# A change to a kernel

A Trainium2 kernel in Tile. Each change is traced through the code before it is run; then its result is given, and at the end why.

## The inputs

From the reference program:

~~~python
D_MODEL = 1024
BATCH = 1
SEQ = 1024
DEPTH = 1
DEC_BATCH = 8
DEC_SEQ = 16
PAST_LEN = 1024
CHUNK = 64
Q_BLOCK = 128
HG_HEADS = 4
HG_DK = 128
HG_DV = 128
MLA_HEADS = 4
MLA_NOPE = 128
MLA_ROPE = 64
MLA_V = 128
Q_LORA = 384
KV_LORA = 256
ROPE_THETA = 10000.0
MLA_SCALE = (MLA_NOPE + MLA_ROPE) ** -0.5
MIX_WIDTH = HG_HEADS * HG_DV + MLA_HEADS * MLA_V
IN_WIDTH = 2 * HG_HEADS * HG_DK + 2 * HG_HEADS * HG_DV + Q_LORA + KV_LORA + MLA_ROPE
D_FF = 2816
CONV_W = 3
EPS = 1e-6
kernel_name = 'hymba_hgrn2_mla_convglu_adaln_stream_step'
_drawn_inputs = setup_inputs
def setup_inputs(seed: int = 0) -> dict:
    key = jax.random.key(seed)
    ks = jax.random.split(key, 26)
    D = D_MODEL
    L = DEPTH
    def nrm(k, shape, scale):
        return jax.random.normal(k, shape, jnp.float32) * scale
    return {
        'x_prompt': nrm(ks[0], (BATCH, SEQ, D), 1.0),
        'x_sample': nrm(ks[1], (DEC_BATCH, DEC_SEQ, D), 1.0),
        'c_prompt': nrm(ks[2], (BATCH, D), 1.0),
        'c_sample': nrm(ks[3], (DEC_BATCH, D), 1.0),
        'cache_kv_latent': nrm(ks[4], (L, DEC_BATCH, PAST_LEN, KV_LORA), 1.0),
        'cache_k_rope': nrm(ks[5], (L, DEC_BATCH, PAST_LEN, MLA_ROPE), 1.0),
        'state_hgrn': nrm(ks[6], (L, DEC_BATCH, HG_HEADS, HG_DK, HG_DV), 0.5),
        'state_ffn_conv': nrm(ks[7], (L, DEC_BATCH, CONV_W - 1, D_FF), 1.0),
        'w_ada': nrm(ks[8], (L, D, 6 * D), 0.5 * D ** -0.5),
        'b_ada': nrm(ks[9], (L, 6 * D), 0.01),
        'norm_mix_gain': 1.0 + nrm(ks[10], (L, D), 0.02),
        'w_in': nrm(ks[11], (L, D, IN_WIDTH), D ** -0.5),
        'hg_lb_logits': nrm(ks[12], (L + 1, HG_HEADS * HG_DK), 0.1),
        'hg_norm_gain': 1.0 + nrm(ks[13], (L, HG_DV), 0.02),
        'mla_q_norm_gain': 1.0 + nrm(ks[14], (L, Q_LORA), 0.02),
        'mla_kv_norm_gain': 1.0 + nrm(ks[15], (L, KV_LORA), 0.02),
        'w_uq': nrm(ks[16], (L, Q_LORA, MLA_HEADS * (MLA_NOPE + MLA_ROPE)), Q_LORA ** -0.5),
        'w_uk': nrm(ks[17], (L, KV_LORA, MLA_HEADS, MLA_NOPE), KV_LORA ** -0.5),
        'w_uv': nrm(ks[18], (L, KV_LORA, MLA_HEADS, MLA_V), KV_LORA ** -0.5),
        'w_out': nrm(ks[19], (L, MIX_WIDTH, D), MIX_WIDTH ** -0.5),
        'norm_ffn_gain': 1.0 + nrm(ks[20], (L, D), 0.02),
        'w_up': nrm(ks[21], (L, D, 2 * D_FF), D ** -0.5),
        'conv_w': nrm(ks[22], (L, CONV_W, D_FF), CONV_W ** -0.5),
        'conv_b': nrm(ks[23], (L, D_FF), 0.01),
        'w_down': nrm(ks[24], (L, D_FF, D), D_FF ** -0.5),
        'final_norm_gain': 1.0 + nrm(ks[25], (D,), 0.02),
    }
def setup_inputs(seed=0):
    import zlib
    import numpy as np
    out = dict(_drawn_inputs(seed))
    spreads = {}
    factors = {'cache_kv_latent': 5.074,
     'cache_k_rope': 8.0,
     'norm_mix_gain': 2.996,
     'hg_norm_gain': 8.0,
     'mla_q_norm_gain': 8.0,
     'mla_kv_norm_gain': 3.011,
     'w_uq': 2.827,
     'w_uk': 3.138,
     'norm_ffn_gain': 8.876,
     'conv_b': 37.322,
     'final_norm_gain': 7.757}
    for name, (base, spread) in spreads.items():
        noise = np.random.default_rng([zlib.crc32(name.encode()), seed]).standard_normal(out[name].shape)
        drawn = base * np.exp(spread * noise) if base else spread * noise
        out[name] = __import__('jax').numpy.asarray(drawn.astype(out[name].dtype))
    for name, factor in factors.items():
        out[name] = (out[name] * factor).astype(out[name].dtype)
    return out
~~~

## The kernel

This version passes the check below. Parts that the changes do not touch are left out, as marked.

~~~python
import math
from contextlib import ExitStack
import numpy as np
import concourse.bacc as bacc
import concourse.bass as bass
import concourse.tile as tile
from concourse import mybir
from concourse.bass_utils import run_bass_kernel_spmd
F32 = mybir.dt.float32
F32R = mybir.dt.float32r
U8 = mybir.dt.uint8
AF = mybir.ActivationFunctionType
ALU = mybir.AluOpType
AX = mybir.AxisListType
P = 128
DM = 1024
SEQ = 1024
NB = 8
DS = 16
NSMP = NB * DS
T = SEQ + NSMP
PAST = 1024
HH = 4
QL = 384
KVL = 256
ROPE = 64
DFF = 2816
NFF = DFF // P
# ... lines 29 to 31 left out
KT = DM // P
TG = 384
NTG = 3
NT = T // P
EXT = 2 + SEQ + NB * (DS + 2)
# ... lines 37 to 48 left out
V_GFIN = 64
V_QG = 72
V_KVG = 75
# ... lines 52 to 72 left out
def _rope_tables():
# ... lines 74 to 77 left out
    cos = np.cos(ang.astype(np.float64)).astype(np.float32)
    sin = np.sin(ang.astype(np.float64)).astype(np.float32)
    return np.tile(cos, (4, 1)), np.concatenate([-sin, sin, -sin, sin], 0)
def layout(i):
# ... lines 82 to 90 left out
    wa = g["w_ada"][0].reshape(KT, P, 6, KT, P)
# ... lines 92 to 95 left out
    def unit(a):
        return a.reshape(a.shape[0] // P, P, a.shape[1]).transpose(1, 0, 2)
    def cols(a, o, n=P):
        return unit(a[:, o:o + n])
    kp = w[:, 2688:2752]
# ... lines 101 to 114 left out
    lat = g["cache_kv_latent"][0]
# ... lines 116 to 142 left out
OUTS = {
# ... lines 144 to 150 left out
def unlayout(o):
    y = o["y"].reshape(DM, T).T
    lat = o["lat_o"].reshape(KVL, T).T
    kpe = o["kpe_o"].T
    cv = o["cv_o"].transpose(2, 3, 1, 0).reshape(9, 2, DFF)
# ... lines 156 to 168 left out
class Layer:
    def __init__(self, tc, I, O, ctx):
        self.tc, self.nc, self.I, self.O = tc, tc.nc, I, O
        e = ctx.enter_context
        self.cp = e(tc.tile_pool(name="cp", bufs=1))
        self.wp = e(tc.tile_pool(name="wp", bufs=1))
        self.up = e(tc.tile_pool(name="up", bufs=1))
        self.pp = e(tc.tile_pool(name="pp", bufs=1, space=bass.MemoryType.PSUM))
        self.dp = e(tc.tile_pool(name="dp", bufs=1, space=bass.MemoryType.DRAM))
        self.n = 0
        self.lab = "k"
        self.bg, self.slow = [], []
    def name(self, s):
        self.n += 1
        import sys
# ... lines 184 to 190 stand in the diff
        return self.up.tile([P, n], F32, tag="t", bufs=12, name=self.name(k))
    def ps(self, tag="mm"):
        return self.pp.tile([P, 512], F32, tag=tag, bufs=4, name=self.name(tag))
# ... lines 194 to 209 stand in the diff
        nc.sync.dma_start(raw, src)
        nc.scalar.copy(hi, raw)
        (eng or nc.gpsimd).tensor_sub(lo, raw, hi.bitcast(F32))
        return hi, lo
    def w(self, shape, dt=F32):
        return self.wp.tile(list(shape), dt, tag="w", bufs=7, name=self.name("w"))
    def split(self, hi, lo, raw):
        self.nc.scalar.copy(hi, raw)
        self.nc.vector.tensor_sub(lo, raw, hi.bitcast(F32))
    def mm3(self, out, w, x, start, stop):
        mm = self.nc.tensor.matmul
        mm(out, lhsT=w[0], rhs=x[0], start=start, stop=False)
        mm(out, lhsT=w[0], rhs=x[1], start=False, stop=False)
        mm(out, lhsT=w[1], rhs=x[0], start=False, stop=stop)
    def rstd(self, r, v, l):
        nc = self.nc
        nc.scalar.activation(l, v, AF.Ln)
        nc.scalar.activation(r, l, AF.Exp, scale=-0.5)
        nc.vector.tensor_mul(l, r, r)
        nc.vector.scalar_tensor_tensor(l, v, -0.5, l, op0=ALU.mult, op1=ALU.mult)
        nc.vector.scalar_tensor_tensor(r, l, 1.5, r, op0=ALU.add, op1=ALU.mult)
    def ms(self, v, sq, n, tag="bg"):
        nc = self.nc
        w = sq.shape[-1]
        for o in range(0, w, 512):
            m = min(512, w - o)
            p = self.ps(tag)
            nc.tensor.matmul(p[:, :m], lhsT=self.ones, rhs=sq[:, o:o + m], start=True, stop=True)
            nc.vector.tensor_scalar(v[:, o:o + m], p[:, :m], 1.0 / n, EPS, op0=ALU.mult, op1=ALU.add)
    def explog(self):
        self.tc.keep_in_program_order(self.nc.scalar.preload_act_table_set("natural_log_exp_and_others"))
    def constants(self):
        nc, I = self.nc, self.I
        self.vec = self.const([P, NV])
# ... lines 244 to 260 left out
        V = self.vec
# ... lines 262 to 264 left out
        a, b = V[:, V_LB:V_LB + 4], V[:, V_LB + 4:V_LB + 8]
# ... lines 266 to 269 left out
        nc.scalar.activation(ea, ea, AF.Exp)
        nc.scalar.activation(eb, eb, AF.Exp)
        nc.vector.tensor_add(eb, ea, eb)
        nc.vector.reciprocal(eb, eb)
# ... lines 274 to 287 stand in the diff
                nc.tensor.matmul(
                    part[32 * j:32 * j + 32, :256], lhsT=self.sc[:, 4 * half + j], rhs=w[half][:, j],
# ... lines 290 to 296 stand in the diff
        for j, (m, i) in enumerate(ADA_BLOCKS[b]):
            bias = self.vec[:, V_BADA + 8 * m + i:V_BADA + 8 * m + i + 1]
            o = self.mod[:, m, i]
            r = res[:, 9 * j:9 * j + 9]
            if m in (SC1, SC2):
                g = (V_GMIX if m == SC1 else V_GFFN) + i
# ... lines 303 to 312 stand in the diff
        nc = self.nc
        n = min(hi, SEQ)
        if n > lo:
            nc.scalar.activation(t[:, lo:n], t[:, lo:n], AF.Identity, bias=self.mod[:, sh, kt, 0:1], scale=self.mod[:, sc, kt, 0:1])
        if hi > SEQ:
            v = t[:, SEQ:T].rearrange("p (b t) -> p b t", t=DS)
            nc.vector.tensor_mul(v, v, self.smod(sc, kt))
            nc.vector.tensor_add(v, v, self.smod(sh, kt))
    def front(self):
# ... lines 322 to 335 stand in the diff
        ws = [self.wload(I["w_in"][j], [P, KT, P], nc.vector) for j in range(2)]
        stats(0)
        wa = [self.ada_load(0)]
        load(1)
        wa.append(self.ada_load(1))
        load(2)
        h = [(self.u(dt=F32R, s="hh"), self.u(dt=F32R, s="hl")) for _ in range(KT)]
        banks = [self.ps("mm") for _ in range(4)] + [self.ps("bg") for _ in range(2)]
        def prep(kt, g):
            x = xs[kt]
            nc.gpsimd.tensor_mul(x[:, cs[g]], x[:, cs[g]], r[:, cs[g]])
            self.modulate(x, kt, SC1, SH1, TG * g, TG * g + TG)
            self.split(h[kt][0][:, cs[g]], h[kt][1][:, cs[g]], x[:, cs[g]])
# ... lines 349 to 362 stand in the diff
                stats(kt + 1)
            for g in (1, 2):
                if 0 <= kt - g < KT:
                    prep(kt - g, g)
                    mult(kt - g, g)
        self.h = h
        outs = []
        for i in range(2):
            o = self.u(s="po")
            for g in range(NTG):
# ... lines 373 to 382 stand in the diff
            for kt in range(KT):
                hi, lo = self.h[kt]
                self.mm3(p[:, :TG], (w[0][:, kt], w[1][:, kt]), (hi[:, c], lo[:, c]), kt == 0, kt == KT - 1)
            if scale is None:
                nc.scalar.copy(o[:, c], p[:, :TG])
            else:
                nc.scalar.mul(o[:, c], p[:, :TG], scale)
            self.step(steps)
        return o
    def vpair(self, pr, steps=3):
# ... lines 393 to 395 left out
        for j in range(NT):
            p = self.ps()
            for kt in range(KT):
                hi, lo = self.h[kt]
                c = slice(P * j, P * j + P)
                w = ws[kt // 4]
                self.mm3(p[:, :256], (hi[:, c], lo[:, c]), (w[0][:, kt % 4], w[1][:, kt % 4]), kt == 0, kt == KT - 1)
            for i in range(2):
                nc.scalar.copy(vs[i][:, j], p[:, P * i:P * i + P])
            if j % 3 == 2:
                self.step(steps)
# ... lines 407 to 436 stand in the diff
                    nc.gpsimd.tensor_copy(vw(X, 0), vw(k, 0))
                    nc.vector.tensor_mul(vw(X, 1), vw(hq, 1), vw(f, 1))
                else:
                    nc.scalar.activation(vw(X, 0), vw(Sa, 0), AF.Exp)
                    nc.scalar.activation(vw(X, 1), vw(Pa, 1), AF.Exp)
                    nc.gpsimd.tensor_mul(vw(X, 0), vw(X, 0), vw(k, 0))
                    nc.vector.tensor_mul(vw(X, 1), vw(X, 1), vw(hq, 1))
                n = ns // (2 * h)
                tf = vw(Pa, 0)[:, :, h - 1:h].to_broadcast([P, n, h])
# ... lines 446 to 450 left out
            pb = self.ps("bg")
# ... lines 452 to 466 left out
            if h == 0:
                nc.vector.tensor_mul(A, pv, mb)
            else:
                nc.vector.copy_predicated(A[:, :nt], mb, pv)
# ... lines 471 to 477 stand in the diff
        nc.scalar.activation(X[:, :, 1], half(Pa, 1), AF.Exp)
        nc.vector.tensor_mul(X[:, :, 0], X[:, :, 0], half(k, 0))
        nc.vector.tensor_mul(X[:, :, 1], X[:, :, 1], half(hq, 1))
        tf = half(Pa, 0)[:, :, 63:64].to_broadcast([P, 8, 64])
        ts = half(Pa, 1)[:, :, 63:64].to_broadcast([P, 8, 64])
        nc.vector.tensor_add(half(Sa, 0), half(Sa, 0), ts)
        nc.vector.tensor_add(half(Pa, 1), half(Pa, 1), tf)
        nc.scalar.activation(Pa, Pa, AF.Exp)
        nc.scalar.activation(Sa, Sa, AF.Exp)
        yield
        pb = self.ps("bg")
        for j in range(8):
            nc.tensor.matmul(pb[:64, 64 * j:64 * j + 64], lhsT=X[:, j, 0], rhs=X[:, j, 1], start=True, stop=True)
        nc.scalar.copy(AF_[:64, :8, 64:], pb[:64].rearrange("p (j t) -> p j t", t=64))
# ... lines 492 to 498 stand in the diff
            for j in range(m):
# ... lines 500 to 506 stand in the diff
                nc.tensor.matmul(pb[:, P * (j - o):P * (j - o) + P], lhsT=kn[:, j], rhs=v[:, j], start=True, stop=True)
            for j in range(o, o + 4):
                u = pb[:, P * (j - o):P * (j - o) + P]
                if j == 0:
                    nc.vector.tensor_copy(S[:, 0], u)
                else:
# ... lines 513 to 521 stand in the diff
            pb = self.ps("bg")
            nc.tensor.matmul(pb, lhsT=kn[:, 8], rhs=vb[:, o:o + 4], start=True, stop=True)
# ... lines 524 to 530 stand in the diff
            for j in range(o, o + m):
                c = slice(P * (j - o), P * (j - o) + P)
                nc.tensor.matmul(pb[:, c], lhsT=v[:, j], rhs=AF_[:, j], start=True, stop=j == 0)
                if 0 < j < 8:
                    nc.tensor.matmul(pb[:, c], lhsT=S[:, j - 1], rhs=hq[:, P * j:P * j + P], start=False, stop=True)
                elif j == 8:
                    for b in range(NB):
                        nc.tensor.matmul(
                            pb[:, P * (j - o) + DS * b:P * (j - o) + DS * b + DS], lhsT=s0[:, b],
                            rhs=hq[:, SEQ + DS * b:SEQ + DS * b + DS], start=False, stop=b == NB - 1,
                        )
# ... lines 542 to 548 stand in the diff
        nc.gpsimd.tensor_mul(gate, gate, ot)
        nc.vector.tensor_mul(ot, gate, r)
        nc.scalar.dma_start(self.mix[hd], ot)
        yield
    def phase_b(self):
        self.mix = [self.dp.tile([P, T], F32, name=self.name("mix")) for _ in range(8)]
        first = self.front()
        vs = [None] * HH
        for hd in range(HH):
            if hd == 0:
                hf, hg = first
            else:
                hf, hg = self.unit(3 * hd), self.unit(3 * hd + 1)
            hq = self.unit(3 * hd + 2, HSCALE)
            if hd % 2 == 0:
                vs[hd], vs[hd + 1] = self.vpair(hd // 2)
            self.drain()
# ... lines 566 to 619 stand in the diff
                self.split(hi, lo, raw)
                for i, j in enumerate(pr):
                    wq[j] = (hi[:, i], lo[:, i])
            w = wq[u]
            if u < 4:
                hi, lo = self.u([P, SEQ], F32R, s="qh"), self.u([P, SEQ], F32R, s="ql")
                self.q[u] = (hi, lo)
            else:
                raw = self.u(s="qr")
            for g in range(NTG):
# ... lines 630 to 667 stand in the diff
        for h in (2 * pr, 2 * pr + 1):
            hi, lo = self.u([P, SEQ], F32R, s="Kh"), self.u([P, SEQ], F32R, s="Kl")
            for o in (0, 512):
                p = self.ps()
                for c in range(2):
                    w = [a[:, c, P * h:P * h + P] for a in self.wuk]
                    self.mm3(p, w, [a[:, o:o + 512] for a in self.lats[c]], c == 0, c == 1)
                nc.scalar.copy(hi[:, o:o + 512], p)
                nc.vector.tensor_sub(lo[:, o:o + 512], p, hi[:, o:o + 512].bitcast(F32))
            K.append((hi, lo))
        V = []
# ... lines 679 to 693 left out
        for p, _ in pieces:
# ... lines 695 to 711 left out
    def scores(self, h, pj, K):
        nc, mm = self.nc, self.nc.tensor.matmul
        qh, ql = self.q[h]
        qs = self.qs[h]
        r0 = 64 * (h % 2)
        Ps = []
        for i in (2 * pj, 2 * pj + 1):
# ... lines 719 to 722 left out
            pt = self.w([P, SEQ])
# ... lines 724 to 738 left out
    def values(self, h, pj, Ps, V):
        nc = self.nc
        po = self.ps("bg")
        nk = 2 * pj + 2
        Ts = []
        for k in range(0, nk, 2):
            pb = self.ps("bg")
            last = k == nk - 2
            w = 384 if last else 512
            nc.tensor.transpose(pb[:, 0:128], Ps[0][:, P * k:P * k + P], self.ident)
            nc.tensor.transpose(pb[:, 128:256], Ps[1][:, P * k:P * k + P], self.ident)
# ... lines 750 to 756 stand in the diff
        for k in range(nk):
            vv = [a[:, k % 4, P * (h % 2):P * (h % 2) + P] for a in V[k // 4]]
            t = Ts[k // 2]
            if k == nk - 1:
                self.mm3(po[:, 128:256], vv, (t[:, 0, 256:384], t[:, 1, 256:384]), False, True)
            else:
                c = slice(256 * (k % 2), 256 * (k % 2) + 256)
                self.mm3(po[:, :256], vv, (t[:, 0, c], t[:, 1, c]), k == 0, False)
        o = self.s([P, 256])
        nc.scalar.copy(o, po[:, :256])
# ... lines 767 to 775 stand in the diff
                mm(p[:, P * h:P * h + P], lhsT=wk[:, h, P * c:P * c + P], rhs=self.qn_s[:, h], start=True, stop=True)
            for h in range(HH):
                nc.scalar.copy(ql[:, c, :, h], p[:, P * h:P * h + P].rearrange("p (b t) -> p b t", t=DS))
        ln = self.s([P, KVL])
        p = self.ps("bg")
# ... lines 781 to 787 stand in the diff
            lT, ln_ = [], []
            kp = self.u([P, PAST], s="kp")
            nc.sync.dma_start(kp, I["kpeT"][pr])
            for b in bs:
                a = [self.u([P, PAST], s="lT") for _ in range(2)]
                for c in range(2):
                    nc.sync.dma_start(a[c], I["latT"][b, :, c])
                lT.append(a)
            for b in bs:
                a = [self.u([P, 4, KVL], s="ln") for _ in range(2)]
# ... lines 798 to 804 stand in the diff
                    r = slice(64 * j, 64 * j + 64)
                    if o < PAST:
                        sl = slice(o, o + w)
                        k = [lT[j][c][:, sl] for c in range(2)] + [kp[r, sl]]
                    else:
                        sl = slice(DS * b, DS * b + DS)
                        k = [self.lat_s[:, c, sl] for c in range(2)] + [self.kp_s[r, sl]]
# ... lines 812 to 814 left out
            new = self.s([P, DS])
            pb = self.ps("bg")
# ... lines 817 to 820 left out
                ps.append(self.ps("bg"))
# ... lines 822 to 843 left out
                pb = self.ps("bg")
# ... lines 845 to 848 left out
            po = self.ps("bg")
            for k in range(NT):
                for j in range(2):
                    rhs = ln if k == 8 else ln_[j][k // 4][:, k % 4]
                    mm(po[64 * j:64 * j + 64, :KVL], lhsT=PT[:, k, 64 * j:64 * j + 64], rhs=rhs, start=k == 0, stop=k == NT - 1, tile_position=(0, 64 * j))
            ol = self.s([P, KVL])
            nc.scalar.copy(ol, po[:, :KVL])
            yield
            pb = self.ps("bg")
            for c in range(2):
# ... lines 859 to 881 stand in the diff
            if pr == 1:
                self.bg.append(self.sample_mla())
            for i in range(2):
                h = 2 * pr + i
                for pj in range(4):
                    Ps = self.scores(h, pj, K[i])
# ... lines 888 to 892 left out
    def mixed(self, g):
        nc = self.nc
        ms = []
        for k in range(0, KT, 3):
            n = min(3, KT - k)
            raw, hi, lo = self.u([P, 3, TG], s="mr"), self.u([P, 3, TG], F32R, s="mh"), self.u([P, 3, TG], F32R, s="ml")
# ... lines 899 to 903 left out
    def proj_out(self, g, ms):
        nc = self.nc
        c = slice(TG * g, TG * g + TG)
        acc = self.s([P, TG])
        for d in range(KT):
            w = self.wload(self.I["w_out"][d], [P, KT, P])
            p = self.ps()
            for k in range(KT):
                self.mm3(p[:, :TG], (w[0][:, k], w[1][:, k]), ms[k], k == 0, k == KT - 1)
            self.residual(self.x2[d], p, d, g, G1)
# ... lines 914 to 927 stand in the diff
        r, v = self.s([P, TG]), self.s([P, TG])
        self.ms(v, acc, DM)
        self.rstd(r, v, acc)
        for d in range(KT):
            t = self.u([P, T], s="t")
            nc.vector.tensor_mul(t[:, c], self.x2[d][:, c], r)
            self.modulate(t, d, SC2, SH2, TG * g, TG * g + TG)
# ... lines 935 to 941 stand in the diff
        self.drain()
        ms = self.mixed(2)
        self.h2 = [(self.u(dt=F32R, s="h2h"), self.u(dt=F32R, s="h2l")) for _ in range(KT)]
        for g in range(2):
            self.norm2(g, accs[g])
        self.norm2(2, self.proj_out(2, ms))
    def residual(self, x2, p, d, g, m):
        nc = self.nc
        lo = TG * g
        hi = min(lo + TG, SEQ)
        nc.vector.scalar_tensor_tensor(x2[:, lo:hi], p[:, :hi - lo], self.mod[:, m, d, 0:1], x2[:, lo:hi], op0=ALU.mult, op1=ALU.add)
        if hi - lo < TG:
            t = self.s([P, P])
            nc.vector.tensor_mul(t.rearrange("p (b t) -> p b t", t=DS), p[:, hi - lo:TG].rearrange("p (b t) -> p b t", t=DS), self.smod(m, d))
            nc.vector.tensor_add(x2[:, SEQ:], x2[:, SEQ:], t)
    def ffn(self):
        nc, I, V = self.nc, self.I, self.vec
        sin, sout = self.s([P, NFF, NB, 2]), self.s([P, NFF, 9, 2])
        nc.sync.dma_start(sin, I["st_c"])
        GR = 2
        for q in range(0, NFF, GR):
            gs = []
# ... lines 964 to 970 stand in the diff
                for g in gg:
                    p = self.ps()
                    self.gemm(p, wa[j], g)
                    lo, hi = TG * g, min(TG * g + TG, SEQ)
                    nc.scalar.copy(ext[j][:, 2 + lo:2 + hi], p[:, :hi - lo])
                    if hi - lo < TG:
                        nc.scalar.copy(self.seqs(ext[j], 2)[:, :, 2:], p[:, hi - lo:TG].rearrange("p (b t) -> p b t", t=DS))
            def conv(j):
# ... lines 979 to 985 stand in the diff
                    nc.vector.scalar_tensor_tensor(c[:, :CV], e[:, i:i + CV], w[i], c[:, :CV], op0=ALU.mult, op1=ALU.add)
                nc.scalar.activation(c[:, :CV], c[:, :CV], AF.Gelu)
            def up_v(j, gg):
                if j not in wv:
                    wv[j] = self.wload(I["w_up"][j, 1], [P, KT, P])
                for g in gg:
# ... lines 992 to 998 stand in the diff
                    lo, hi = TG * g, min(TG * g + TG, SEQ)
                    nc.vector.tensor_mul(t[:, lo:hi], c[:, lo:hi], p[:, :hi - lo])
                    if hi - lo < TG:
                        nc.vector.tensor_mul(
                            t[:, SEQ:].rearrange("p (b t) -> p b t", t=DS),
                            self.seqs(c, 2)[:, :, :DS], p[:, hi - lo:TG].rearrange("p (b t) -> p b t", t=DS))
                gh, gl = self.u(dt=F32R, s="gh"), self.u(dt=F32R, s="gl")
                self.split(gh, gl, t)
# ... lines 1007 to 1027 left out
            order = [(d, g) for g in range(NTG) for d in range(KT)] if end else [(d, g) for d in range(KT) for g in range(NTG)]
            for d, g in order:
                c = slice(TG * g, TG * g + TG)
                p = self.ps("bg")
# ... lines 1032 to 1034 left out
                if end:
                    if d == 0:
                        acc = self.s([P, TG])
# ... lines 1038 to 1043 left out
    def gemm(self, p, w, g):
        c = slice(TG * g, TG * g + TG)
        for k in range(KT):
            self.mm3(p[:, :TG], (w[0][:, k], w[1][:, k]), [a[:, c] for a in self.h2[k]], k == 0, k == KT - 1)
    def final(self, g, acc):
        nc = self.nc
        c = slice(TG * g, TG * g + TG)
        v, r = self.s([P, TG]), self.s([P, TG])
        self.ms(v, acc, DM, "mm")
# ... lines 1053 to 1059 stand in the diff
        L = Layer(tc, I, O, ctx)
        L.constants()
        L.phase_b()
        L.phase_c()
        L.phase_d()
        L.ffn()
def kernel(**inputs):
    arrays = layout(inputs)
    nc = bacc.Bacc("TRN2", target_bir_lowering=False, num_devices=1)
    I = {k: nc.dram_tensor(f"in_{k}", a.shape, mybir.dt.from_np(a.dtype), kind="ExternalInput").ap() for k, a in arrays.items()}
    O = {k: nc.dram_tensor(f"out_{k}", list(s), F32, kind="ExternalOutput").ap() for k, s in OUTS.items()}
# ... lines 1071 to 1074 left out
~~~

## The check

Each version is built for the chip and then run in the instruction-level simulator with its race detector on. The run must end, and the outputs must be finite and agree with the reference within bounds. A version can fail by a data race, a semaphore race, a deadlock, NaN or inf, wrong values, a read of memory that it has not written, or a refusal by the build. The simulator fills memory that was never written with NaN and refuses most reads of bytes that still belong to an earlier tile. Tile gives a tile its slot at its first write; tiles of one tag take their slots in the order in which the code first writes them, while other ready work may be reordered; a deadlock over slots is found when the kernel is built. The race detector takes semaphore waits and drains, with what follows from them, as order. Queue order serves between TensorE's matmuls and transposes, except in the row-tile case below; on another engine it does not order a compute instruction's write after an earlier compute instruction's read, whatever the distance. It also counts as data races, when nothing orders them, two engines on one PSUM bank and 32-partition quadrant, reads included; two matmuls from different row tiles of one tiling mode into one bank and quadrant; and two Pool instructions in which different Q7 cores both read or both write the same 16 partitions, the cores being counted from each operand's start partition. A wait on an engine's compute instruction covers its earlier compute instructions. Most reads of SBUF or PSUM bytes last written under another tensor's name are refused, padding included.

## Change 1, to the kernel above

~~~diff
--- before.py
+++ after.py
@@ -184,7 +184,9 @@
         f = sys._getframe(2).f_code.co_name
         return f"{f}_{s}{self.n}"
     def u(self, shape=(P, T), dt=F32, s="u"):
-        return self.up.tile(list(shape), dt, tag="u", bufs=36, name=self.name(s))
+        return self.up.tile(list(shape), dt, tag="u", bufs=24, name=self.name(s))
+    def b(self, shape=(P, T), dt=F32, s="b"):
+        return self.up.tile(list(shape), dt, tag="b", bufs=12, name=self.name(s))
     def s(self, shape, dt=F32):
         return self.up.tile(list(shape), dt, tag="s", bufs=5, name=self.name("s"))
     def t(self, n=1, k="t"):
@@ -194,16 +196,17 @@
     def const(self, shape, dt=F32):
         return self.cp.tile(list(shape), dt, name=self.name("c"))
     def step(self, n):
-        for q, m in ((self.bg, n), (self.slow, 1)):
-            while m > 0 and q:
-                try:
-                    next(q[0])
-                    m -= 1
-                except StopIteration:
-                    q.pop(0)
-    def drain(self):
-        while self.bg:
-            self.step(1000)
+        for _ in range(n):
+            self.advance(self.bg)
+        for _ in range(2):
+            self.advance(self.slow)
+    def advance(self, gens):
+        for g in list(gens):
+            if next(g, self) is self:
+                gens.remove(g)
+    def drain(self, gens=None):
+        while gens or (gens is None and self.bg):
+            self.advance(gens or self.bg)
     def wload(self, src, shape, eng=None):
         nc = self.nc
         raw, hi, lo = self.w(shape), self.w(shape, F32R), self.w(shape, F32R)
@@ -274,14 +277,13 @@
         self.lb, self.omlb = self.const([P, 4]), self.const([P, 4])
         nc.vector.tensor_mul(self.lb, ea, eb)
         nc.vector.tensor_scalar(self.omlb, self.lb, -1.0, 1.0, op0=ALU.mult, op1=ALU.add)
-    def ada_load(self, b):
-        w = [self.u([P, 4, 256], s="wa") for _ in range(2)]
+    def ada_load(self, b, new=None):
+        w = [(new or self.u)([P, 4, 256], s="wa") for _ in range(2)]
         for i in range(2):
             self.nc.sync.dma_start(w[i], self.I["w_ada"][b, :, 4 * i:4 * i + 4])
         return w
-    def ada(self, b, w=None):
-        nc = self.nc
-        w = w or self.ada_load(b)
+    def ada(self, b, w):
+        nc = self.nc
         part = self.ps("bg")
         for half in range(2):
             for j in range(4):
@@ -290,7 +292,8 @@
                     start=half == 0, stop=half == 1, tile_position=(0, 32 * j),
                 )
         sb = self.s([P, 256])
-        nc.vector.tensor_copy(sb, part[:, :256])
+        nc.scalar.copy(sb, part[:, :256])
+        yield
         res = self.ps("bg")
         for j in range(2):
             nc.tensor.matmul(res[:, 9 * j:9 * j + 9], lhsT=sb[:, P * j:P * j + P], rhs=self.sel, start=True, stop=True)
@@ -303,10 +306,12 @@
                 nc.vector.tensor_scalar(o, r, bias, self.vec[:, g:g + 1], op0=ALU.add, op1=ALU.mult)
             else:
                 nc.vector.tensor_scalar_add(o, r, bias)
+        yield
     def ada_rest(self):
         for b in range(8, 24):
-            self.ada(b)
+            w = self.ada_load(b, self.b)
             yield
+            yield from self.ada(b, w)
     def smod(self, m, i):
         return self.mod[:, m, i, 1:9].unsqueeze(2).to_broadcast([P, NB, DS])
     def modulate(self, t, kt, sc, sh, lo, hi):
@@ -322,14 +327,14 @@
         nc, I = self.nc, self.I
         self.lab = "fr"
         cs = [slice(TG * g, TG * g + TG) for g in range(NTG)]
-        xs = [self.u(s="x") for _ in range(KT)]
-        acc, v, r = self.u(), self.u(), self.u()
+        xs = [self.b(s="x") for _ in range(KT)]
+        acc, v, r = self.b(), self.b(), self.b()
         def load(g):
             for kt in range(KT):
                 nc.sync.dma_start(xs[kt][:, cs[g]], I["x"][kt, :, cs[g]])
         def stats(g):
             for kt in range(KT):
-                self.sumsq(acc[:, cs[g]], xs[kt][:, cs[g]], kt == 0)
+                self.sumsq(acc[:, cs[g]], xs[kt][:, cs[g]], kt == 0, nc.vector)
             self.ms(v[:, cs[g]], acc[:, cs[g]], DM, "mm")
             self.rstd(r[:, cs[g]], v[:, cs[g]], acc[:, cs[g]])
         load(0)
@@ -349,14 +354,16 @@
         def mult(kt, g):
             for i in range(2):
                 self.mm3(banks[3 * i + g][:, :TG], (ws[i][0][:, kt], ws[i][1][:, kt]), (h[kt][0][:, cs[g]], h[kt][1][:, cs[g]]), kt == 0, kt == KT - 1)
-        self.ada(0, wa[0])
+        for _ in self.ada(0, wa[0]):
+            pass
         for kt in range(KT + 2):
             if kt < KT:
                 prep(kt, 0)
             if kt + 2 < KT:
                 wa.append(self.ada_load(kt + 2))
             if kt + 1 < KT:
-                self.ada(kt + 1, wa[kt + 1])
+                for _ in self.ada(kt + 1, wa[kt + 1]):
+                    pass
             if kt < KT:
                 mult(kt, 0)
             if kt < 2:
@@ -373,10 +380,10 @@
                 nc.scalar.copy(o[:, TG * g:TG * g + TG], banks[3 * i + g][:, :TG])
             outs.append(o)
         return outs
-    def unit(self, j, scale=None, steps=3):
+    def unit(self, j, scale=None, steps=3, new=None):
         nc = self.nc
         w = self.wload(self.I["w_in"][j], [P, KT, P])
-        o = self.u(s="po")
+        o = (new or self.u)(s="po")
         for g in range(NTG):
             c = slice(TG * g, TG * g + TG)
             p = self.ps()
@@ -407,30 +414,30 @@
         return vs
     def hgrn(self, hd, hf, hg, hq, v):
         nc, I = self.nc, self.I
-        s0 = self.u([P, NB, P], s="s0")
+        s0 = self.b([P, NB, P], s="s0")
         nc.sync.dma_start(s0, I["st_h"][hd])
-        f, gate = self.u(s="f"), self.u(s="gate")
+        f, gate = self.b(s="f"), self.b(s="gate")
         nc.scalar.activation(f, hf, AF.Sigmoid)
         nc.scalar.activation(gate, hg, AF.Sigmoid)
         self.explog()
         nc.vector.tensor_scalar(f, f, self.omlb[:, hd:hd + 1], self.lb[:, hd:hd + 1], op0=ALU.mult, op1=ALU.add)
-        k = self.u(s="k")
+        k = self.b(s="k")
         nc.vector.tensor_scalar(k, f, -1.0, 1.0, op0=ALU.mult, op1=ALU.add)
         yield
-        Pa, Sa = self.u(s="Pa"), self.u(s="Sa")
+        Pa, Sa = self.b(s="Pa"), self.b(s="Sa")
         nc.scalar.activation(Pa, f, AF.Ln)
         nc.gpsimd.memset(Sa, 0.0)
         nc.vector.scalar_tensor_tensor(gate, hg, self.vec[:, V_HGG:V_HGG + 1], gate, op0=ALU.mult, op1=ALU.mult)
         yield
         A = self.s([P, NT, 32])
-        AF_ = self.u([P, NT, P], s="AF")
+        AF_ = self.b([P, NT, P], s="AF")
         nc.gpsimd.memset(AF_, 0.0)
         for li, h in enumerate(LEVELS + (32,)):
             ns = T if h <= 8 else SEQ
             if h == 0:
                 xl, xr = k, hq
             else:
-                X = self.u(s="X")
+                X = self.b(s="X")
                 def vw(a, i):
                     return a[:, :ns].rearrange("p (n two h) -> p n two h", two=2, h=h)[:, :, i]
                 if h == 1:
@@ -471,7 +478,7 @@
             yield
         for c in range(0, P, 32):
             nc.vector.tensor_copy(AF_[c:c + 32, :, c:c + 32], A[c:c + 32])
-        X = self.u([P, 8, 2, 64], s="X")
+        X = self.b([P, 8, 2, 64], s="X")
         def half(a, i):
             return a[:, :SEQ].rearrange("p (j c t) -> p j c t", c=2, t=64)[:, :, i]
         nc.scalar.activation(X[:, :, 0], half(Sa, 0), AF.Exp)
@@ -492,7 +499,7 @@
         yield
         nc.gpsimd.tensor_mul(Sa, Sa, k)
         nc.vector.tensor_mul(hq, hq, Pa)
-        kn = self.u([P, NT, P], s="kn")
+        kn = self.b([P, NT, P], s="kn")
         for o in range(0, NT, 4):
             m = min(4, NT - o)
             pb = self.ps("bg")
@@ -500,7 +507,7 @@
                 nc.tensor.transpose(pb[:, P * j:P * j + P], Sa[:, P * (o + j):P * (o + j) + P], self.ident)
             nc.scalar.copy(kn[:, o:o + m], pb[:, :P * m].rearrange("p (j t) -> p j t", t=P))
         yield
-        S = self.u([P, 8, P], s="S")
+        S = self.b([P, 8, P], s="S")
         for o in range(0, 8, 4):
             pb = self.ps("bg")
             for j in range(o, o + 4):
@@ -513,9 +520,9 @@
                     nc.vector.scalar_tensor_tensor(S[:, j], S[:, j - 1], Pa[:, P * j + P - 1:P * j + P], u, op0=ALU.mult, op1=ALU.add)
             yield
         nc.scalar.dma_start(self.O["sp_o"][hd], S[:, 7])
-        vb = self.u([P, NB, P], s="vb")
+        vb = self.b([P, NB, P], s="vb")
         nc.gpsimd.tensor_mul(vb, v[:, 8:9].to_broadcast([P, NB, P]), self.bmask.unsqueeze(2).to_broadcast([P, NB, P]))
-        sn = self.u([P, NB, P], s="sn")
+        sn = self.b([P, NB, P], s="sn")
         dec = Pa[:, SEQ:].rearrange("p (b t) -> p b t", t=DS)[:, :, DS - 1:DS].to_broadcast([P, NB, P])
         nc.gpsimd.tensor_mul(sn, s0, dec)
         for o in range(0, NB, 4):
@@ -524,7 +531,7 @@
             nc.vector.tensor_add(sn[:, o:o + 4], sn[:, o:o + 4], pb.rearrange("p (b t) -> p b t", t=P))
         nc.scalar.dma_start(self.O["ss_o"][hd], sn)
         yield
-        ot, sq = self.u(s="ot"), self.u(s="sq")
+        ot, sq = self.b(s="ot"), self.b(s="sq")
         for o in range(0, NT, 4):
             m = min(4, NT - o)
             pb = self.ps("bg")
@@ -542,7 +549,7 @@
             nc.scalar.copy(ot[:, P * o:P * (o + m)], pb[:, :P * m])
             nc.scalar.activation(sq[:, P * o:P * (o + m)], pb[:, :P * m], AF.Square)
             yield
-        vv, r = self.u(s="vv"), self.u(s="r")
+        vv, r = self.b(s="vv"), self.b(s="r")
         self.ms(vv, sq, P)
         yield
         self.rstd(r, vv, sq)
@@ -566,54 +573,96 @@
             self.bg.append(self.hgrn(hd, hf, hg, hq, vs[hd]))
             if hd == 0:
                 self.slow.append(self.ada_rest())
-    def mla_in(self):
-        nc, I, V = self.nc, self.I, self.vec
-        def normed(tiles, g, n):
-            acc, sq = self.u(s="acc"), self.u(s="sq")
-            nc.scalar.activation(acc, tiles[0], AF.Square)
-            for t in tiles[1:]:
-                nc.scalar.activation(sq, t, AF.Square)
-                nc.vector.tensor_add(acc, acc, sq)
-            v, r = self.u(s="v"), sq
-            self.ms(v, acc, n)
-            self.rstd(r, v, acc)
-            for i, t in enumerate(tiles):
-                nc.vector.scalar_tensor_tensor(t, t, V[:, g + i:g + i + 1], r, op0=ALU.mult, op1=ALU.mult)
-        def rope(t):
-            q = self.u(s="rq")
-            for i in range(4):
-                d, e = 32 * i, 32 * (i ^ 1)
-                nc.sync.dma_start(q[d:d + 32], t[e:e + 32])
-            nc.gpsimd.tensor_mul(t, t, cos)
-            nc.vector.tensor_mul(q, q, sin)
-            nc.vector.tensor_add(t, t, q)
-            return t
-        cq = [self.unit(12 + j, steps=4) for j in range(3)]
-        cos, sin = self.u(s="cos"), self.u(s="sin")
-        nc.sync.dma_start(cos, I["rope"][0])
-        nc.sync.dma_start(sin, I["rope"][1])
-        kp = self.unit(17, steps=4)
-        normed(cq, V_QG, QL)
-        cqs = []
+    def normed(self, tiles, g, n):
+        nc, V = self.nc, self.vec
+        acc, sq = self.b(s="acc"), self.b(s="sq")
+        nc.scalar.activation(acc, tiles[0], AF.Square)
+        for t in tiles[1:]:
+            nc.scalar.activation(sq, t, AF.Square)
+            nc.vector.tensor_add(acc, acc, sq)
+        yield
+        v, r = self.b(s="v"), sq
+        self.ms(v, acc, n)
+        yield
+        self.rstd(r, v, acc)
+        yield
+        for i, t in enumerate(tiles):
+            nc.vector.scalar_tensor_tensor(t, t, V[:, g + i:g + i + 1], r, op0=ALU.mult, op1=ALU.mult)
+    def rope(self, t):
+        nc = self.nc
+        q = self.b(s="rq")
+        for i in range(4):
+            d, e = 32 * i, 32 * (i ^ 1)
+            nc.sync.dma_start(q[d:d + 32], t[e:e + 32])
+        yield
+        nc.gpsimd.tensor_mul(t, t, self.cos)
+        nc.vector.tensor_mul(q, q, self.sin)
+        nc.vector.tensor_add(t, t, q)
+        yield
+    def latent_q(self, cq):
+        yield from self.normed(cq, V_QG, QL)
         for t in cq:
             hi, lo = self.u(dt=F32R, s="cqh"), self.u(dt=F32R, s="cql")
             self.split(hi, lo, t)
-            cqs.append((hi, lo))
-        lat = [self.unit(15 + j, steps=6) for j in range(2)]
-        self.smp = self.u([P, 7, P], s="smp")
+            self.cqs.append((hi, lo))
+            yield
+    def latent_kv(self, lat):
+        nc = self.nc
+        yield from self.normed(lat, V_KVG, KVL)
+        for j, t in enumerate(lat):
+            nc.scalar.dma_start(self.O["lat_o"][j], t)
+            hi, lo = self.b([P, SEQ], F32R, s="lh"), self.b([P, SEQ], F32R, s="ll")
+            self.split(hi, lo, t[:, :SEQ])
+            nc.gpsimd.tensor_copy(self.lat_s[:, j], t[:, SEQ:])
+            self.lats.append((hi, lo))
+            yield
+    def rope_k(self, kp):
+        nc = self.nc
+        yield from self.rope(kp)
+        nc.scalar.dma_start(self.O["kpe_o"], kp[:ROPE])
+        self.kph, self.kpl = self.b([P, SEQ], F32R, s="kh"), self.b([P, SEQ], F32R, s="kl")
+        self.split(self.kph, self.kpl, kp[:, :SEQ])
+        nc.gpsimd.tensor_copy(self.kp_s, kp[:, SEQ:])
+        yield
+    def rope_q(self, h, rr):
+        nc = self.nc
+        yield from self.rope(rr)
+        a, b = self.u([P, SEQ], F32R, s="qs"), self.u([P, SEQ], F32R, s="qs")
+        nc.scalar.copy(a[:64], rr[:64, :SEQ])
+        nc.vector.tensor_sub(a[64:], rr[:64, :SEQ], a[:64].bitcast(F32))
+        nc.scalar.copy(b[64:], rr[64:, :SEQ])
+        nc.vector.tensor_sub(b[:64], rr[64:, :SEQ], b[64:].bitcast(F32))
+        self.qs[h], self.qs[h + 1] = a, b
+        for j in range(2):
+            src = rr[64 * j:64 * j + 64, SEQ:].rearrange("p (b t) -> p b t", t=DS)
+            for d in range(2):
+                nc.vector.tensor_copy(self.qp_s[64 * d:64 * d + 64, :, h + j], src)
+        yield
+    def mla_in(self):
+        nc, I, V = self.nc, self.I, self.vec
+        cq = [self.unit(12 + j, steps=4) for j in range(3)]
+        kp = self.unit(17, steps=4)
+        self.drain()
+        self.smp = self.b([P, 7, P], s="smp")
         self.lat_s, self.kp_s, self.qn_s = self.smp[:, :2], self.smp[:, 2], self.smp[:, 3:]
-        kr = rope(kp)
-        nc.scalar.dma_start(self.O["kpe_o"], kr[:ROPE])
-        self.kph, self.kpl = self.u([P, SEQ], F32R, s="kh"), self.u([P, SEQ], F32R, s="kl")
-        self.split(self.kph, self.kpl, kr[:, :SEQ])
-        nc.gpsimd.tensor_copy(self.kp_s, kr[:, SEQ:])
+        self.cqs, self.lats = [], []
+        self.cos, self.sin = self.b(s="cos"), self.b(s="sin")
+        nc.sync.dma_start(self.cos, I["rope"][0])
+        nc.sync.dma_start(self.sin, I["rope"][1])
+        self.bg.append(self.latent_q(cq))
+        lat = [self.unit(15, steps=2, new=self.b)]
         self.drain()
+        self.bg.append(self.rope_k(kp))
+        lat.append(self.unit(16, steps=2, new=self.b))
+        self.drain()
+        self.bg.append(self.latent_kv(lat))
         self.q, self.qs = [None] * HH, [None] * HH
-        self.qp_s = self.u([P, NB, HH, DS], s="qps")
+        self.qp_s = self.b([P, NB, HH, DS], s="qps")
+        order = (4, 0, 1, 5, 2, 3)
         wq = {}
-        for n, u in enumerate((4, 0, 1, 5, 2, 3)):
+        for n, u in enumerate(order):
             if n % 2 == 0:
-                pr = (4, 0, 1, 5, 2, 3)[n:n + 2]
+                pr = order[n:n + 2]
                 raw, hi, lo = self.w([P, 2, 3, P]), self.w([P, 2, 3, P], F32R), self.w([P, 2, 3, P], F32R)
                 for i, j in enumerate(pr):
                     nc.sync.dma_start(raw[:, i], I["w_uq"][:, j])
@@ -630,38 +679,20 @@
                 c = slice(TG * g, TG * g + TG)
                 p = self.ps()
                 for k in range(3):
-                    self.mm3(p[:, :TG], (w[0][:, k], w[1][:, k]), (cqs[k][0][:, c], cqs[k][1][:, c]), k == 0, k == 2)
+                    self.mm3(p[:, :TG], (w[0][:, k], w[1][:, k]), (self.cqs[k][0][:, c], self.cqs[k][1][:, c]), k == 0, k == 2)
                 if u >= 4:
                     nc.scalar.copy(raw[:, c], p[:, :TG])
-                    continue
-                m = min(TG, SEQ - TG * g)
-                c = slice(TG * g, TG * g + m)
-                nc.scalar.copy(hi[:, c], p[:, :m])
-                nc.vector.tensor_sub(lo[:, c], p[:, :m], hi[:, c].bitcast(F32))
-                if m < TG:
-                    nc.scalar.copy(self.qn_s[:, u], p[:, m:TG])
+                else:
+                    m = min(TG, SEQ - TG * g)
+                    c = slice(TG * g, TG * g + m)
+                    nc.scalar.copy(hi[:, c], p[:, :m])
+                    nc.vector.tensor_sub(lo[:, c], p[:, :m], hi[:, c].bitcast(F32))
+                    if m < TG:
+                        nc.scalar.copy(self.qn_s[:, u], p[:, m:TG])
+                self.step(1)
             if u >= 4:
-                h = 2 * (u - 4)
-                rr = rope(raw)
-                a, b = self.u([P, SEQ], F32R, s="qs"), self.u([P, SEQ], F32R, s="qs")
-                nc.scalar.copy(a[:64], rr[:64, :SEQ])
-                nc.vector.tensor_sub(a[64:], rr[:64, :SEQ], a[:64].bitcast(F32))
-                nc.scalar.copy(b[64:], rr[64:, :SEQ])
-                nc.vector.tensor_sub(b[:64], rr[64:, :SEQ], b[64:].bitcast(F32))
-                self.qs[h], self.qs[h + 1] = a, b
-                for j in range(2):
-                    src = rr[64 * j:64 * j + 64, SEQ:].rearrange("p (b t) -> p b t", t=DS)
-                    for d in range(2):
-                        nc.vector.tensor_copy(self.qp_s[64 * d:64 * d + 64, :, h + j], src)
-            if n == 0:
-                normed(lat, V_KVG, KVL)
-                self.lats = []
-                for j, t in enumerate(lat):
-                    nc.scalar.dma_start(self.O["lat_o"][j], t)
-                    hi, lo = self.u([P, SEQ], F32R, s="lh"), self.u([P, SEQ], F32R, s="ll")
-                    self.split(hi, lo, t[:, :SEQ])
-                    nc.gpsimd.tensor_copy(self.lat_s[:, j], t[:, SEQ:])
-                    self.lats.append((hi, lo))
+                self.bg.append(self.rope_q(2 * (u - 4), raw))
+        self.drain()
     def keys(self, pr):
         nc = self.nc
         K = []
@@ -750,7 +781,7 @@
             if not last:
                 nc.tensor.transpose(pb[:, 256:384], Ps[0][:, P * k + P:P * k + 256], self.ident)
             nc.tensor.transpose(pb[:, w - 128:w], Ps[1][:, P * k + P:P * k + 256], self.ident)
-            t = self.u([P, 2, 512], F32R, s="T")
+            t = self.b([P, 2, 512], F32R, s="T")
             nc.scalar.copy(t[:, 0, :w], pb[:, :w])
             nc.vector.tensor_sub(t[:, 1, :w], pb[:, :w], t[:, 0, :w].bitcast(F32))
             Ts.append(t)
@@ -767,9 +798,9 @@
         nc.scalar.dma_start(self.mix[4 + h][:, 256 * pj:256 * pj + 256], o)
     def sample_mla(self):
         nc, I, mm = self.nc, self.I, self.nc.tensor.matmul
-        wk = self.u([P, HH, KVL], s="wkT")
+        wk = self.b([P, HH, KVL], s="wkT")
         nc.sync.dma_start(wk, I["w_ukT"])
-        ql = self.u([P, 2, NB, HH, DS], s="qlat")
+        ql = self.b([P, 2, NB, HH, DS], s="qlat")
         for c in range(2):
             p = self.ps("bg")
             for h in range(HH):
@@ -781,7 +812,6 @@
         for c in range(2):
             nc.tensor.transpose(p[:, P * c:P * c + P], self.lat_s[:, c], self.ident)
         nc.scalar.copy(ln, p[:, :KVL])
-        olT = self.u([P, 2, HH, P], s="olT")
         yield
         for pr in range(NB // 2):
             bs = (2 * pr, 2 * pr + 1)
@@ -798,7 +828,7 @@
                 for c in range(2):
                     nc.sync.dma_start(a[c], I["lat"][b, :, 4 * c:4 * c + 4])
                 ln_.append(a)
-            pt = self.u([P, T], s="Ps")
+            pt = self.b([P, T], s="Ps")
             nc.gpsimd.memset(pt[:, PAST:], 0.0)
             def score(d, o, w):
                 for j, b in enumerate(bs):
@@ -859,23 +889,28 @@
                 nc.tensor.transpose(pb[:, P * c:P * c + P], ol[:, P * c:P * c + P], self.ident)
             for j, b in enumerate(bs):
                 for c in range(2):
-                    nc.scalar.copy(olT[:, c, :, DS * b:DS * b + DS], pb[:, P * c + 64 * j:P * c + 64 * j + 64].rearrange("p (h t) -> p h t", t=DS))
+                    nc.scalar.copy(ql[:, c, b], pb[:, P * c + 64 * j:P * c + 64 * j + 64].rearrange("p (h t) -> p h t", t=DS))
             yield
         wv = self.u([P, 2, 512], s="wv")
         nc.sync.dma_start(wv, I["w_uv"])
         pb = self.ps("bg")
         for h in range(HH):
             for c in range(2):
-                mm(pb[:, P * h:P * h + P], lhsT=wv[:, c, P * h:P * h + P], rhs=olT[:, c, h], start=c == 0, stop=c == 1)
+                mm(pb[:, P * h:P * h + P], lhsT=wv[:, c, P * h:P * h + P], rhs=ql[:, c, :, h], start=c == 0, stop=c == 1)
         os_ = self.u([P, HH, P], s="os")
         nc.scalar.copy(os_, pb.rearrange("p (h t) -> p h t", t=P))
         for h in range(HH):
             nc.scalar.dma_start(self.mix[4 + h][:, SEQ:], os_[:, h])
         yield
     def phase_c(self):
+        nc = self.nc
         self.mla_in()
-        self.wuk = self.wload(self.I["w_uk"], [P, 2, 512])
-        self.wuv = self.wload(self.I["w_uv"], [P, 2, 512])
+        self.wuk, self.wuv = [], []
+        for a, n in ((self.wuk, "w_uk"), (self.wuv, "w_uv")):
+            raw, hi, lo = self.w([P, 2, 512]), self.u([P, 2, 512], F32R), self.u([P, 2, 512], F32R)
+            nc.sync.dma_start(raw, self.I[n])
+            self.split(hi, lo, raw)
+            a += [hi, lo]
         pend = None
         for pr in range(2):
             K, V = self.keys(pr)
@@ -914,14 +949,15 @@
             self.sumsq(acc, self.x2[d][:, c], d == 0)
             self.step(1)
         return acc
-    def sumsq(self, acc, x, first):
-        nc = self.nc
+    def sumsq(self, acc, x, first, eng=None):
+        nc = self.nc
+        eng = eng or nc.gpsimd
         if first:
             nc.scalar.activation(acc, x, AF.Square)
         else:
             sq = self.s([P, TG])
             nc.scalar.activation(sq, x, AF.Square)
-            nc.vector.tensor_add(acc, acc, sq)
+            eng.tensor_add(acc, acc, sq)
     def norm2(self, g, acc):
         nc = self.nc
         c = slice(TG * g, TG * g + TG)
@@ -935,7 +971,7 @@
             self.split(self.h2[d][0][:, c], self.h2[d][1][:, c], t[:, c])
     def phase_d(self):
         nc, I = self.nc, self.I
-        self.x2 = [self.u(s="x2") for _ in range(KT)]
+        self.x2 = [self.b(s="x2") for _ in range(KT)]
         for d in range(KT):
             nc.sync.dma_start(self.x2[d], I["x"][d])
         accs = [self.proj_out(g, self.mixed(g)) for g in range(2)]
@@ -964,7 +1000,7 @@
             ext, cv, wa, wv, gt, pv = {}, {}, {}, {}, {}, {}
             def up_a(j, gg):
                 if j not in ext:
-                    ext[j] = self.u([P, EXT], s="ext")
+                    ext[j] = self.b([P, EXT], s="ext")
                     wa[j] = self.wload(I["w_up"][j, 0], [P, KT, P])
                     nc.gpsimd.memset(ext[j][:, :2], 0.0)
                     nc.gpsimd.tensor_copy(self.seqs(ext[j], 2)[:, :, :2], sin[:, j])
@@ -979,7 +1015,7 @@
                 e = ext[j]
                 nc.gpsimd.tensor_copy(sout[:, j, :8], e[:, SEQ:SEQ + 18 * 8].rearrange("p (n c) -> p n c", c=18)[:, :, :2])
                 nc.gpsimd.tensor_copy(sout[:, j, 8], e[:, EXT - 2:])
-                c = cv[j] = self.u([P, EXT], s="cv")
+                c = cv[j] = self.b([P, EXT], s="cv")
                 w = [V[:, V_CW + NFF * i + j:V_CW + NFF * i + j + 1] for i in range(3)]
                 nc.vector.tensor_scalar(c[:, :CV], e[:, :CV], w[0], V[:, V_CB + j:V_CB + j + 1], op0=ALU.mult, op1=ALU.add)
                 for i in (1, 2):
@@ -992,7 +1028,7 @@
                     pv[j, g] = self.ps()
                     self.gemm(pv[j, g], wv[j], g)
             def gate(j):
-                t = self.u(s="g")
+                t = self.b(s="g")
                 c = cv[j]
                 for g in range(NTG):
                     p = pv[j, g]
@@ -1053,7 +1089,12 @@
         self.rstd(r, v, acc)
         for d in range(KT):
             y = self.u([P, TG], s="y")
-            nc.vector.scalar_tensor_tensor(y, self.x2[d][:, c], self.vec[:, V_GFIN + d:V_GFIN + d + 1], r, op0=ALU.mult, op1=ALU.mult)
+            gain = self.vec[:, V_GFIN + d:V_GFIN + d + 1]
+            if d % 3 == 2:
+                nc.gpsimd.tensor_mul(y, self.x2[d][:, c], r)
+                nc.scalar.mul(y, y, gain)
+            else:
+                nc.vector.scalar_tensor_tensor(y, self.x2[d][:, c], gain, r, op0=ALU.mult, op1=ALU.mult)
             nc.sync.dma_start(self.O["y"][d, :, c], y)
 def body(tc, I, O):
     with ExitStack() as ctx:
~~~

### Trace

1. Hunks, in diff order.
- `u` shrinks from 36 to 24 slots; new tag `b` has 12.
- `step`/`drain` now advance every generator in a list; `slow` moves twice per step.
- `ada_load`/`ada`: `ada` becomes a generator, `sb` is copied on ScalarE; `ada_rest` loads into `b` and yields after the load.
- `front`: `xs`, `acc`, `v`, `r` go to `b`; the stats sum names `nc.vector`; `ada` is exhausted by a loop.
- `unit` gains `new`; all printed `hgrn` tiles go to `b`.
- `mla_in` is split into generators `latent_q`, `latent_kv`, `rope_k`, `rope_q`.
- `values`: `T` goes to `b`. `sample_mla`: `wk`, `ql`, `pt` go to `b`; `olT` is dropped for `ql`.
- `phase_c`: `wuk`/`wuv` hi and lo move from `w` to `u`.
- `sumsq` adds on Pool by default; `x2`, `ext`, `cv`, `g` go to `b`; `final` uses Pool then ScalarE for d = 2, 5.

2. Space. Before: 36 slots, the largest tile `ext`, 1170 x 4 = 4680 bytes. After: 12 slots of 4680 and 24 whose largest printed tile is 4608. No growth.

3. Method for slots. First writes within a tag follow code order, so if the live tiles fit at every first write in program order, the earliest unfinished instruction can always go on. The rest is counting live tiles.

4. `front`. `b`: 8 `x` + 3 = 11. `u`: 16 `h` plus `wa`. At trip kt, `wa[kt+2]` is loaded before `ada(kt + 1, ...)`, so two loads, 4 tiles, live: at most 20. PSUM `bg`: two banks held, plus `part`, then `res`: 4 of 4, with `part` free once `sb` is copied. All fit.

5. `phase_b`, `u`. Head 1: 16 `h`, head 0's hf/hg/hq, two `v`, three new: 24 of 24. Head 2: 16 + head 1's three + `vs[1]` + three new + two `v` = 25 if nothing had died. Does that overrun? The first `self.step(steps)` in `unit(6)` runs head 1's reads of `hf` and `hg` (the sigmoids and the `gate` product lie before its second yield). By `vpair` both are dead: 23. Head 3: at most 16 + 3 + 2 + 3 = 24. This closes if `vpair`'s outputs are in `u` (their allocation is left out), and more easily otherwise.

6. `phase_b`, `b`. In `hgrn`, at level 1: `s0`, `f`, `gate`, `k`, `Pa`, `Sa`, `AF_`, `X` = 8, or 9 with two `X`. `ada_rest` adds 2: 11. Later: `s0`, `gate`, `Pa`, `AF_`, `kn`, `S`, `vb`, `sn` = 8, plus 2. `self.drain()` precedes each append, so two `hgrn` never overlap.

7. Does `ada_rest` finish before `mod` is needed? 16 blocks of 3 yields: 48 advances, and one more to end. Steps after the append: head 1 has 9, head 2 has 9 + 3, head 3 has 9: 30 steps, 60 advances. Done inside `phase_b`, although the new `drain` no longer moves `slow`.

8. `mla_in`, `u`. At `cq` and `kp`: 16 `h`, head 3's three, `vs[3]`, then four new: 24 at most. After the drain: 16 + 3 `cq` + `kp` = 20. `latent_q` takes a pair and frees one `cq` each trip: 22, 23, 24. The last trip fits exactly, since `lat` units use `new=self.b`. After `unit(16)`, `h` dies; then 6 `cq` halves, 8 `q`, 4 `qs` and up to 2 `qr`: 20.

9. `mla_in`, `b`. `cos`, `sin`, `smp`, `lat` x2, `kph`, `kpl` = 7; `normed` adds `acc`, `sq`, `v`: 10. Can `rope_q` overlap it? It is appended after unit u = 4's three steps, by which time `latent_kv` has passed its third yield. Next step: the scratch dies, `lh`, `ll` come, `lat0` dies, `rq` comes: 9. Next: two more, 11; then `lat1` and `rq` die and `qp_s` is first written. Peak 11. Ordering of values: `self.drain()` stands after `latent_q` and `rope_k`, and at the end, so `cqs`, `lats`, `qs` are filled before use; `latent_kv` writes `lat_s` and `rope_q` writes `qp_s` before `sample_mla`.

10. `phase_c`, `b`, pair 0: `smp`, `kph`, `kpl`, 4 `lats`, `qp_s` = 8. `values` keeps every `t` in `Ts`; at pj = 3, nk = 8 gives 4: 12 of 12. Pair 1: `lats` die with `keys(1)`, leaving 4 + `wk`, `ql`, `pt` + 4 `T` = 11.

11. `phase_c`, `u`. 8 `q` + 4 `qs` + 4 weight halves + 4 `K`, plus `V` as two hi/lo pairs by its indexing (allocation left out): 24. At `keys(1)` heads 0 and 1 are dead: 6 + 4 + 4 + 4, plus old `V` 4 if still pending: 22. `sample_mla` then loads `kp` + 4 `lT` + 4 `ln` = 9 beside 6 + 8 = 14: 23. If its second advance came before the pending `values` of pair 0, the sum would be 27. Where that `values` stands against the steps is in left-out lines of `scores` and `phase_c`; nothing printed shows the overrun.

12. `phase_d`. `b`: 8 `x2` + `smp`, `qp_s`, `ql`, `pt` = 12 of 12; `wk` dies in the generator's first part, and dropping `olT` makes this fit. `u`: 9 sample + 6 `ms` + raw = 16. After the drain: 6 `ms` + 16 `h2` + one `t` = 23.

13. `ql` reuse. Are queries overwritten before their read? `ql[:, c, b]` is written for `b in bs` at the end of that pair, after its scores; other pairs have other `b`, and Tile orders writes after reads. The shape [P, HH, DS] matches the rearranged source. The last matmul takes `ql[:, c, :, h]`, b then t, columns 16b + t, as `olT` had. A 3-D `rhs` against a flat output is already accepted with `vb[:, o:o + 4]`.

14. `ffn`, `b`: 8 `x2`; `ext[j]` dies in `conv(j)`, which creates `cv[j]`, so two j need at most three tiles, `t` included: 11. `u`: 16 `h2` + 4 halves = 20, plus `y`. The left-out down-projection loads cannot be counted.

15. Engines. `sumsq` and `final` on Pool touch SBUF only, all 128 partitions from partition 0 for each operand, so each core stays on its own 16; Tile places the waits. `nc.scalar.copy(sb, part...)` is a legal ScalarE read of PSUM. `nc.scalar.mul(y, y, gain)` takes a [P, 1] operand; the Trainium skill says ScalarE's scale may be an immediate or a per-partition pointer. `s` gets no new lasting tile except `sb` across one yield, beside `A`: within 5. `split` on `wuk`/`wuv` writes F32R whole before `keys` reads.

16. Weighing. Several counts reach 24 or 12 exactly without exceeding them. The riskiest access is the first write of the `b` tiles in `phase_d`, closed by `nc.scalar.copy(ql[:, c, b], ...)`, which removes `olT` and keeps the count at 12. A residual risk is a slot deadlock through step 11's left-out lines. The forecast is a pass.

Verdict before the run: it passes the check (chance of passing: 77 in 100).

### Result

The version passed the check.

## Why change 1 passed

A near version deadlocked:

~~~text
DeadlockException: Deadlock detected!
Tile sample_mla_Ps1052_6998 (needed by I-6999, InstMemset from kernel.py::833) is waiting for a slot of tag 'b' of pool 'up' (bufs=12); all of that tag's slots are held by mla_in_qps547_4651, mla_in_smp515_4425, phase_d_x2982_6661, phase_d_x2983_6662, phase_d_x2984_6663, phase_d_x2985_6664, phase_d_x2986_6665, phase_d_x2987_6666, phase_d_x2988_6667, phase_d_x2989_6668, sample_mla_olT805_5907, sample_mla_qlat800_5883.
[cut]
~~~

From that version to this one:

~~~diff
--- before.py
+++ after.py
@@ -813,5 +813,4 @@
             nc.tensor.transpose(p[:, P * c:P * c + P], self.lat_s[:, c], self.ident)
         nc.scalar.copy(ln, p[:, :KVL])
-        olT = self.b([P, 2, HH, P], s="olT")
         yield
         for pr in range(NB // 2):
@@ -891,5 +890,5 @@
             for j, b in enumerate(bs):
                 for c in range(2):
-                    nc.scalar.copy(olT[:, c, :, DS * b:DS * b + DS], pb[:, P * c + 64 * j:P * c + 64 * j + 64].rearrange("p (h t) -> p h t", t=DS))
+                    nc.scalar.copy(ql[:, c, b], pb[:, P * c + 64 * j:P * c + 64 * j + 64].rearrange("p (h t) -> p h t", t=DS))
             yield
         wv = self.u([P, 2, 512], s="wv")
@@ -898,5 +897,5 @@
         for h in range(HH):
             for c in range(2):
-                mm(pb[:, P * h:P * h + P], lhsT=wv[:, c, P * h:P * h + P], rhs=olT[:, c, h], start=c == 0, stop=c == 1)
+                mm(pb[:, P * h:P * h + P], lhsT=wv[:, c, P * h:P * h + P], rhs=ql[:, c, :, h], start=c == 0, stop=c == 1)
         os_ = self.u([P, HH, P], s="os")
         nc.scalar.copy(os_, pb.rearrange("p (h t) -> p h t", t=P))
~~~

Tag `b` has 12 slots, and `phase_d` first writes eight `x2` tiles from it while `sample_mla` may still have pairs left. `smp`, `qp_s` and `ql` stay live beside them, which makes 11. The next pair's `pt`, first written by `nc.gpsimd.memset(pt[:, PAST:], 0.0)`, takes the twelfth.

The near version kept `olT = self.b([P, 2, HH, P], s="olT")`. Its message lists exactly twelve holders: `qps`, `smp`, eight `x2`, `olT` and `qlat`. `sample_mla_Ps1052_6998`, needed by I-6999, had no slot. The holders are still needed by later work, so none could be released.

This version writes the result back with `nc.scalar.copy(ql[:, c, b], ...)`, and the final matmul takes `rhs=ql[:, c, :, h]`. The space is free to reuse: only the `b in bs` slices are overwritten, after that pair's scores, and other pairs use other `b`. The element order is also kept: `[:, c, :, h]` runs over b then t, columns 16b + t, as `olT[:, c, h]` did.

The slot rule, that a tile gets its slot at its first write, is the check's; the counts come from the code and the message. The near version's deadlock is found at build, so it gives no program.

On a chip. No chip run of this version is shown, and a pass in the simulator leaves that open.

The trace in hindsight. The forecast was right. Step 12 decided it: `8 x2 + smp, qp_s, ql, pt = 12`, with the remark that dropping `olT` makes it fit, which with `olT` added is the twelve holders in the near version's message and the `pt` that waits for a slot. Step 13 supplied the other half, the safe reuse of `ql`.

Step 1 is false in "all printed `hgrn` tiles go to `b`": `A = self.s([P, NT, 32])` is printed and stays in tag `s`. Nothing later depends on it; step 15 places `A` in `s`.

The pass settles three doubts that rested on left-out lines: `vpair`'s allocations (step 5), the possible 27 tiles in `u` when the pending `values` meets the sample loads (step 11), and the down-projection loads (step 14). None deadlocked in the build.

To carry over. When tiles move into a smaller slot pool, count the live tiles where a background generator meets the next phase's long-lived tiles; when one buffer is reused to save a slot, check that each slice is read before it is overwritten and that the new index order matches.
